# A change to a kernel

A Trainium2 kernel in Tile. Each change is traced through the code before it is run; then its result is given, and at the end why.

## The inputs

From the reference program:

~~~python
D_MODEL = 1024
BATCH = 1
SEQ = 2048
DEPTH = 1
D_MIX = D_MODEL
GDN_HEADS = 4
GDN_DK = 128
GDN_DV = 128
GDN_CHUNK = 64
CONV_K = 4
A_LOG_MIN = 1.0
A_LOG_MAX = 8.0
DIFF_HEADS = 4
DIFF_D = 64
ROPE_THETA = 10000.0
Q_BLOCK = 128
LAMBDA_STD = 0.1
EPS = 1e-6
SUBLN_EPS = 1e-5
GDN_QK = GDN_HEADS * GDN_DK
GDN_V = GDN_HEADS * GDN_DV
DIFF_QK = DIFF_HEADS * 2 * DIFF_D
DIFF_V = DIFF_HEADS * 2 * DIFF_D
SPLIT_SIZES = (GDN_QK, GDN_QK, GDN_V, GDN_V, GDN_HEADS, GDN_HEADS,
               DIFF_QK, DIFF_QK, DIFF_V, DIFF_V)
D_IN_PROJ = sum(SPLIT_SIZES)
CONV_CH = 2 * GDN_QK + GDN_V
kernel_name = "hybrid_gdn_diffattn_parallel_heads"
_drawn_inputs = setup_inputs
def setup_inputs(seed: int = 0) -> dict:
    key = jax.random.key(seed)
    ks = jax.random.split(key, 16)
    nrm = lambda k, shape, std: jax.random.normal(k, shape, jnp.float32) * std
    return {
        "x": jax.random.normal(ks[0], (BATCH, SEQ, D_MODEL), jnp.float32),
        "w_norm": 1.0 + nrm(ks[1], (DEPTH, D_MODEL), 0.02),
        "w_in": nrm(ks[2], (DEPTH, D_MODEL, D_IN_PROJ), D_MODEL ** -0.5),
        "conv_w": nrm(ks[3], (DEPTH, CONV_K, CONV_CH), CONV_K ** -0.5),
        "a_log": jnp.log(jax.random.uniform(ks[4], (DEPTH, GDN_HEADS), jnp.float32, A_LOG_MIN, A_LOG_MAX)),
        "dt_bias": nrm(ks[5], (DEPTH, GDN_HEADS), 0.1),
        "gdn_norm_w": 1.0 + nrm(ks[6], (DEPTH, GDN_DV), 0.02),
        "q_norm_w": 1.0 + nrm(ks[7], (DEPTH, DIFF_D), 0.02),
        "k_norm_w": 1.0 + nrm(ks[8], (DEPTH, DIFF_D), 0.02),
        "lambda_q1": nrm(ks[9], (DEPTH, DIFF_D), LAMBDA_STD),
        "lambda_k1": nrm(ks[10], (DEPTH, DIFF_D), LAMBDA_STD),
        "lambda_q2": nrm(ks[11], (DEPTH, DIFF_D), LAMBDA_STD),
        "lambda_k2": nrm(ks[12], (DEPTH, DIFF_D), LAMBDA_STD),
        "subln_w": 1.0 + nrm(ks[13], (DEPTH, 2 * DIFF_D), 0.02),
        "w_out": nrm(ks[14], (DEPTH, D_MIX, D_MODEL), D_MIX ** -0.5),
    }
def setup_inputs(seed=0):
    import zlib
    import numpy as np
    out = dict(_drawn_inputs(seed))
    spreads = {}
    factors = {'w_norm': 2.973,
     'dt_bias': 8.0,
     'gdn_norm_w': 27.946,
     'q_norm_w': 8.0,
     'k_norm_w': 8.0,
     'lambda_q1': 28.092,
     'lambda_k1': 42.113,
     'lambda_k2': 26.976,
     'subln_w': 34.266,
     'lambda_q2': 8.0}
    for name, (base, spread) in spreads.items():
        noise = np.random.default_rng([zlib.crc32(name.encode()), seed]).standard_normal(out[name].shape)
        drawn = base * np.exp(spread * noise) if base else spread * noise
        out[name] = __import__('jax').numpy.asarray(drawn.astype(out[name].dtype))
    for name, factor in factors.items():
        out[name] = (out[name] * factor).astype(out[name].dtype)
    return out
~~~

## The kernel

This version passes the check below. Parts that the changes do not touch are left out, as marked.

~~~python
import math
from contextlib import ExitStack
import concourse.bass as bass
import concourse.tile as tile
from concourse import mybir
from concourse._compat import with_exitstack
F32 = mybir.dt.float32
F32R = mybir.dt.float32r
BF16 = mybir.dt.bfloat16
AF = mybir.ActivationFunctionType
ALU = mybir.AluOpType
AX = mybir.AxisListType
PSUM = bass.MemoryType.PSUM
DRAM = bass.MemoryType.DRAM
P = 128
S = 2048
D = 1024
KT = D // P
H = 4
EPS = 1e-6
SUBLN_EPS = 1e-5
FLT_MAX = 3.4028234e38
LAM_INIT = 0.8 - 0.6 * math.exp(-0.3 * 0)
COL_QA, COL_KA, COL_VA, COL_ZA, COL_BA = 0, 512, 1024, 1536, 2048
COL_QB, COL_KB, COL_VB, COL_ZB = 2056, 2568, 3080, 3592
HALF = 1024
TB = 512
NC = S // P
class Flow:
    class Engine:
        def __init__(self, flow, engine, name):
            self.flow, self.engine, self.name = flow, engine, name
# ... lines 33 to 77 left out
        self.end, self.t, self.last = 0.0, 0.0, None
# ... lines 79 to 82 left out
    def signal(a, b):
        if a is None:
            return 0
        if a == b:
            return {"DVE": 130, "ACT": 150, "POOL": 100}.get(a, 0)
        return 280 if b == "PE" else 200 if a == "PE" else 80 if a == "POOL" else 160
    def after(self, b):
        return self.end + self.signal(self.last, b)
    def op(self, engine, ns, reads=()):
        if engine != self.last:
            self.t = self.after(engine)
            self.last = engine
        elif self.wrote in reads:
            self.t = max(self.t, self.after(engine))
        s = max(self.free[engine], self.t)
        if self.lock:
            for a, b in self.locks["POOL" if engine == "DVE" else "DVE"]:
                if a <= s < b:
                    s = b
            self.locks[engine] = self.locks[engine][-7:] + [(s, s + ns)]
        self.free[engine] = s + ns
        self.busy[engine] += ns
        self.end = max(self.end, s + ns)
    def mm(self, out, lhsT, rhs, **kw):
        n = math.prod(rhs.shape[1:])
        rows, parts = {F32: (2, 2)}.get(lhsT.dtype, (1, 1))
        share = 0.5 if lhsT.dtype == F32R and lhsT.shape[0] == 64 else 1
        mode = tuple(128 if d > 64 else 64 if d > 32 else 32 for d in (lhsT.shape[0], lhsT.shape[-1]))
        if mode != self.mode:
            self.op("PE", 93)
            self.mode = mode
        ns = rows * n / 2.4 + (4 if parts > 1 else 11 if n < 512 else 16)
        self.passes(parts, max(ns * share, 52), (lhsT.shape[-1] / 1.2 + 2) * share)
        return self.nc.tensor.matmul(out=out, lhsT=lhsT, rhs=rhs, **kw)
    def passes(self, parts, ns, load):
        self.op("PE", max(0, load - self.under) + (parts - 1) * max(ns, load) + ns)
        self.under = ns
    def tr(self, out, in_, identity):
        if self.mode != (128, 128):
            self.op("PE", 93)
            self.mode = (128, 128)
        self.passes(1, 110, 109)
        return self.nc.tensor.transpose(out=out, in_=in_, identity=identity)
    def dma(self, out, in_, run=1024, by="SP", **kw):
        if by == "SP":
            if len(self.dmas) > 7:
                self.free["SP"] = max(self.free["SP"], self.dmas[-8])
            self.op("SP", 475)
        else:
            self.op(by, 60)
            self.end += 415
        s = max(self.free["DMA"], self.end + 650)
        self.free["DMA"] = s + 4 * math.prod(out.shape) / 250 * (2 if run < 512 else 1)
        (self.nc.sync if by == "SP" else self.nc.scalar).dma_start(out=out, in_=in_, **kw)
        if by == "SP":
            self.dmas.append(self.free["DMA"] + 1200)
        return self.free["DMA"] + 1200
    def ring(self, name, n, t=0.0):
        self.rings[name] = [t] * n
    def release(self, name):
        self.rings[name].append(self.after("PE"))
    def pick(self, **cost):
        return min(cost, key=lambda e: max(self.free[e], self.after(e)) + cost[e])
    def on(self, name):
        return {"ACT": self.scalar, "DVE": self.vector, "POOL": self.gpsimd}[name]
    def add(self, gen, priority):
        self.streams.append([priority, 0.0, gen, "PE", None, None])
    def step(self, s, start):
        self.end, self.t, self.last, self.wrote = start, start, None, None
        self.stream = s
        ring, held = s[5], False
        if ring is not None:
            held = ring[0] == "+"
            ring = ring.lstrip("+")
            q = self.rings[ring]
            q.remove(min(q))
        for y in s[2]:
            engine, wait, cond, s[5] = y if len(y) == 4 else (*y, None)
            s[3], s[4] = engine, cond
            if wait is None:
                wait = self.signal(self.last, engine)
            s[1] = wait if callable(wait) else max(start, self.end + wait)
            break
        else:
            self.streams.remove(s)
        if ring is not None and not held:
            self.release(ring)
    def run(self):
        for s in list(self.streams):
            self.step(s, 0.0)
        while self.streams:
            best = None
            for s in self.streams:
                if s[4] is not None and not s[4]():
                    continue
                start = s[1]() if callable(s[1]) else s[1]
                if s[3] == "PE":
                    start += self.slack
                start = max(start, self.free[s[3]])
                if s[5] is not None:
                    q = self.rings.get(s[5].lstrip("+"))
                    if not q:
                        continue
                    start = max(start, min(q))
                key = (round(start / 100), s[0])
                if best is None or key < best[0]:
                    best = (key, s, start)
            assert best is not None, "no piece can go on"
            self.step(best[1], best[2])
@with_exitstack
def hybrid_kernel(ctx: ExitStack, tc: tile.TileContext, x, w_norm, w_in, conv_w, a_log, dt_bias,
# ... lines 194 to 200 left out
    const = ctx.enter_context(tc.tile_pool(name="const", bufs=1))
    dram = ctx.enter_context(tc.tile_pool(name="dram", bufs=1, space=DRAM))
    def r(ap):
        return ap.bitcast(F32R)
    def f(ap):
        return ap.bitcast(F32)
    gdx = [dram.tile([4, P, H, 4, P], F32, name=f"gdx{i}") for i in range(4)]
    l_s = [dram.tile([8, P, H, 192], F32, name=f"l_s{i}") for i in range(2)]
    d_s = [dram.tile([P, 2, 1024], F32, name=f"d_s{i}") for i in range(2)]
    qk_s = [[dram.tile([P, 2, S], F32, name=f"qk{i}_{h}") for h in range(H)] for i in range(2)]
    v_s = [[dram.tile([S, 2 * P], F32, name=f"v{i}_{j}") for j in range(2)] for i in range(2)]
    za_s = dram.tile([S, 512], F32, name="za_s")
    zb_s = [dram.tile([P, S], F32, name=f"zb_s{h}") for h in range(H)]
    o_s = dram.tile([P, 2 * H, S], F32, name="o_s")
    part = dram.tile([S, D], F32, name="part")
    hx_s = [[dram.tile([P, KT, TB], F32, name=f"hx{i}_{j}") for j in range(2)] for i in range(2)]
    fl = Flow(nc)
    mm, tr, dma = fl.mm, fl.tr, fl.dma
    act, dve, pool = fl.scalar, fl.vector, fl.gpsimd
    PE, AC, DV, PO, SP = (("PE", None, None), ("ACT", None, None), ("DVE", None, None), ("POOL", None, None),
                          ("SP", None, None))
    NOW = -5000
    ident = const.tile([P, P], F32, name="ident")
    mhalf = const.tile([P, 1], F32, name="mhalf")
    nc.vector.memset(mhalf, -0.5)
    phalf = const.tile([P, 1], F32, name="phalf")
    nc.vector.memset(phalf, 0.5)
    hist = const.tile([P, 12, 3], F32, name="hist")
    nc.vector.memset(hist, 0.0)
    le_blk = const.tile([P, P + 4], F32, name="le_blk")
    le, blk = le_blk[:, :P], le_blk[:, P:]
    gt = const.tile([P, P], F32R, name="gt")
    cw = const.tile([P, 4, 12], F32, name="cw")
    gnw = const.tile([P, P], F32, name="gnw")
    sub = const.tile([P, 1], F32, name="sub")
    dtb = const.tile([P, H], F32, name="dtb")
    alog = const.tile([P, H], F32, name="alog")
    lams = const.tile([P, 2], F32, name="lams")
    wqk = const.tile([P, 2, 64], F32, name="wqk")
    wng = const.tile([P, 2, 64], F32, name="wng")
    ab = const.tile([P, NC, 8], F32, name="ab")
    lsc = const.tile([P, 2], F32, name="lsc")
    lrec = [const.tile([P, 2, 2], F32, name=f"lrec{i}") for i in range(2)]
    eps_s = const.tile([P, 1], F32, name="eps_s")
    thr = const.tile([P, 1], F32, name="thr")
    names = ("beta", "nbeta", "eg", "neg_eg", "egr", "egl", "ghi", "glo", "sv", "iv")
    stat = [{n: const.tile([P, H, 8], F32, name=f"{n}{i}") for n in names} for i in range(2)]
    tmp = [const.tile([P, H, 8], F32, name=f"tmp{i}") for i in range(3)]
    le_ = const.tile([P, 2], F32, name="le_")
    negl = const.tile([P, 1], F32, name="negl")
    sg = const.tile([P, 1], F32, name="sg")
    ea = const.tile([P, H], F32, name="ea")
    c_done = [0]
    T_C = 9000
    pl, pr_ = ExitStack(), ExitStack()
    def tp_(stack, name, side, bufs=1, **kw):
        return stack.enter_context(tc.tile_pool(name=name, bufs=bufs, side=side, reuse_waits="tile", **kw))
    wk = tp_(pl, "wk", "left")
    wp = tp_(pl, "wp", "left", 2)
    hn = tp_(pl, "hn", "left", 2)
    ps_i = tp_(pl, "ps_i", "left", 3, space=PSUM)
    ps_x = tp_(pl, "ps_x", "left", 2, space=PSUM)
    ga = tp_(pr_, "ga", "right")
    ps_g = tp_(pr_, "ps_g", "right", 3, space=PSUM)
    for name, n in (("I", 3), ("X", 2), ("G", 3)):
        fl.ring(name, n)
    def bcast(src):
        return src[0:1, :].to_broadcast([P, src.shape[1]])
    def consts():
        yield "SP", T_C, None
        dma(out=gnw, in_=bcast(gdn_norm_w))
        c_done[0] = 1
        t0 = ga.tile([P, 1024], F32, name="fsX", tag="fsX")
# ... lines 274 to 278 left out
        todo += [(lamv[:, i], bcast(w)) for i, w in enumerate((lambda_q1, lambda_k1, lambda_q2, lambda_k2))]
        todo += [(wqk[:, 0], bcast(q_norm_w)), (wqk[:, 1], bcast(k_norm_w))]
        yield "PE", (lambda: t_c), None, "G"
        tp = ps_g.tile([P, P], F32, name="psg")
        tr(out=tp[:, :48], in_=ct[:48], identity=ident[:48, :48])
        yield DV
        dve.tensor_copy(out=cw.rearrange("p i c -> p (i c)"), in_=tp[:, :48])
        c_done[0] = 2
        for o, i in todo:
            yield "SP", NOW, lambda: n_xl[0] >= XC
            t_c = dma(out=o, in_=i)
        yield SP
        fl.op("SP", 475)
        nc.sync.dma_start(out=sub, in_=subln_w[0].rearrange("(p o) -> p o", o=1), allow_slow_non_contiguous=True)
        yield "DVE", (lambda: t_c + 2000), None
        dve.tensor_copy(out=gt, in_=gt_)
        dve.tensor_scalar(out=sub, in0=sub, scalar1=1.0 - LAM_INIT, scalar2=None, op0=ALU.mult)
        for i in range(2):
            dve.tensor_tensor(out=lamp[:, i], in0=lamv[:, 2 * i], in1=lamv[:, 2 * i + 1], op=ALU.mult)
# ... lines 298 to 301 left out
    GA, GD_, GQ, GV, GZ = range(5)
# ... lines 303 to 307 left out
    passes = [(0, g_za[::-1] + g_gd), (1, g_za[::-1] + g_gd + g_at + g_zb), (0, g_at + g_zb)]
    groups = [(ip, half, kind, arg) for ip, (half, gs) in enumerate(passes) for kind, arg in gs]
    def cols(kind, arg):
        if kind == GA:
            return [(COL_ZA + 256 * arg, 256)] + ([(COL_BA, 8)] if arg == 0 else [])
        if kind == GD_:
            return [((COL_QA, COL_KA, COL_VA)[c] + h * P, P) for c, h in arg]
        if kind == GQ:
            return [(COL_QB + arg * P, P), (COL_KB + arg * P, P)]
        return [((COL_VB if kind == GV else COL_ZB) + 256 * arg, 256)]
    NW, NX5, NXB, NTI, NLR = 264, 3, 2, 5, 4
    W = {}
    w_done = [0]
    HX = {}
    x_ready = [{} for _ in range(6)]
    x_used = [0] * 6
    t_wr, t_wd = [0.0, 0.0], [0.0] * len(groups)
    def w_stream():
        for gi, (ip, half, kind, arg) in enumerate(groups):
            rng = cols(kind, arg)
            n = sum(c for _, c in rng)
            if gi == 1:
                fl.stream[0] = 2
            wrs = []
            for kh in range(2):
                yield "SP", (lambda: t_wr[kh]), lambda: n_xl[0] >= (1 + kh, XW)[gi] if gi < 2 else True
                wr = wk.tile([P, 4, NW], F32, name="wr", bufs=2)
                o = 0
                for c0, c in rng:
                    t = dma(out=wr[:, :, o:o + c],
                            in_=w_in[kh * 512:(kh + 1) * 512, c0:c0 + c].rearrange("(k p) c -> p k c", p=P))
                    o += c
                wrs.append((wr, t))
            wh = wl = None
            for kh in range(2):
                wr, t = wrs[kh]
                k4 = slice(kh * 4, kh * 4 + 4)
                yield "SP", NOW, lambda: w_done[0] > gi - 2
                t = max(t, t_wd[gi - 2] if gi > 1 else 0)
                e = min(("ACT", 96 + 3.3 * n), ("DVE", 69 + 2.1 * n), key=lambda a: max(fl.free[a[0]], t) + a[1])[0]
                yield e, (lambda: t), None
                if kh == 0:
                    wh = wp.tile([P, KT, NW], F32R, name="wh")
                    wl = wp.tile([P, KT, NW], F32R, name="wl")
                if e == "ACT":
                    act.activation(wh[:, k4, :n], wr[:, :, :n], AF.Copy)
                else:
                    dve.tensor_copy(out=wh[:, k4, :n], in_=wr[:, :, :n])
                e = WL[gi * 2 + kh] if gi < 2 else fl.pick(DVE=4.2 * n, POOL=8.5 * n)
                yield e, None, None
                fl.on(e).tensor_tensor(out=wl[:, k4, :n], in0=wr[:, :, :n], in1=f(wh[:, k4, :n]), op=ALU.subtract)
                t_wr[kh] = fl.after("SP")
                W[gi] = (wh, wl, *W.get(gi, ())[2:], fl.after("PE"))
    t_xu = [0.0] * 6
    XW = 8
    XC = 8
    WL = ("DVE", "DVE", "DVE", "DVE")
    PX = (2, 0)
    live5, t_5, t_wn, n_xl = [0], [0.0], [], [0]
    wnb = []
    xq, x_buf = {}, [(0.0, "wk")] * NXB
    def x_load():
        for n in range(16):
            def best():
                b = x_buf + ([(t_5[0], "ga")] if live5[0] < NX5 else [])
                return min(b) if b else None
            yield "SP", (lambda: best()[0]), best
            bf = best()
            if bf[1] == "wk":
                x_buf.remove(bf)
                xt = wk.tile([P, D], F32, name="xt", bufs=NXB)
            else:
                live5[0] += 1
                xt = ga.tile([P, D], F32, name="x5", bufs=NX5)
            n_xl[0] += 1
            t_x = []
            for hs in ([slice(0, TB), slice(TB, D)] if n == 0 else [slice(0, D)]):
                t_x.append(dma(out=xt[:, hs], in_=x[n * P:(n + 1) * P, hs]))
            xq[n] = (xt, t_x[0], bf[1])
            if n == 0:
                for i in range(2):
                    wnb.append(wk.tile([P, TB], F32, name="wnb", tag=f"t1_{i}"))
                    t_wn.append(dma(out=wnb[i], in_=bcast(w_norm)[:, i * TB:(i + 1) * TB]))
                dma(out=ident, in_=c_ident)
    xs = {}
    def warm():
        z = ga.tile([P, TB], BF16, name="fsT", tag="fsT")
        nc.gpsimd.memset(z, 0.0)
        ps = ps_g.tile([P, TB], F32, name="psg")
        for _ in range(N_WARM):
            nc.tensor.matmul(out=ps, lhsT=z[:, :P], rhs=z, start=True, stop=True)
    N_WARM = 14
    def x_scale(par, of):
        for n in range(par, 16, of):
            early = n < 8
            yield "ACT", (lambda: xq[n][1]), (lambda: n in xq and n_xs[0] == n), "G" if early else "X"
            n_xs[0] += 1
            xt, t_x, kind = xq.pop(n)
            junk = ps_g.tile([P, TB], F32, name="psg") if early else ps_x.tile([P, TB], F32, name="tp")
            ssq = wk.tile([P, 2], F32, name=f"ssqx{par}")
            for i in range(2):
                if i and n == 0:
                    yield "ACT", (lambda: t_x + 4 * P * TB / 360), None
                act.activation(junk, xt[:, i * TB:(i + 1) * TB], AF.Square, scale=D ** -0.5,
                               accum_out=ssq[:, i:i + 1])
            yield PO
            rs = wk.tile([P, 1], F32, name=f"rsx{par}")
            pool.tensor_scalar(out=rs, in0=ssq[:, 0:1], scalar1=ssq[:, 1:2], scalar2=EPS, op0=ALU.add, op1=ALU.add)
            pool.tensor_tensor(out=rs, in0=rs, in1=mhalf, op=ALU.pow)
            t_r, t_s = fl.after("DVE"), []
            for i in range(2):
                yield "DVE", (lambda: max(t_r, t_wn[i])), None
                hs = slice(i * TB, (i + 1) * TB)
                dve.scalar_tensor_tensor(out=xt[:, hs], in0=xt[:, hs], scalar=rs, in1=wnb[i], op0=ALU.mult,
                                         op1=ALU.mult)
                t_s.append(fl.after("PE"))
                xs[n] = (xt, t_s, kind)
    n_xs, n_xt = [0], [0]
    def x_split(par, of):
        for n in range(par, 32, of):
            inst, t, kh = n // 8, n // 2 % 4, n % 2
            yield ("PE", (lambda: max(xs[n // 2][1][n % 2], t_xu[inst - 2] if inst > 1 else 0, t_hx[inst - 2] if inst > 1 else 0)),
                   (lambda: n // 2 in xs and len(xs[n // 2][1]) > n % 2 and n_xt[0] == n and (inst < 2 or x_used[inst - 2])), "+X")
            n_xt[0] += 1
            xt, _, kind = xs[n // 2]
            if inst not in HX:
                HX[inst] = (hn.tile([P, KT, TB], F32R, name="hh"), hn.tile([P, KT, TB], F32R, name="hl"))
            hh, hl = HX[inst]
            tp = ps_x.tile([P, 4, P], F32, name="tp")
            for k in range(4):
                tr(out=tp[:, k], in_=xt[:, (kh * 4 + k) * P:(kh * 4 + k + 1) * P], identity=ident)
            if kh and kind == "wk":
                x_buf.append((fl.after("SP"), kind))
            elif kh:
                live5[0] -= 1
                t_5[0] = max(t_5[0], fl.end)
            tk = (slice(None), slice(kh * 4, kh * 4 + 4), slice(t * P, (t + 1) * P))
            yield AC
            act.activation(hh[tk], tp, AF.Copy)
            yield DV
            dve.tensor_tensor(out=hl[tk], in0=tp, in1=f(hh[tk]), op=ALU.subtract)
            fl.release("X")
            x_ready[inst][t] = max(x_ready[inst].get(t, 0), fl.after("PE"))
            if kh:
                xs.pop(n // 2)
                x_done.add((inst, t))
    x_done = set()
    def hx_store():
        for i in range(2):
            yield "SP", (lambda: max(x_ready[i].values())), lambda: all((i, t) in x_done for t in range(4))
            for kh in range(2):
                for j in range(2):
                    yield "SP", NOW, lambda: w_done[0] >= HXW + 3 * (4 * i + 2 * kh + j) // 4
                    t_hx[i] = dma(out=hx_s[i][j][:, kh * 4:kh * 4 + 4], in_=f(HX[i][j][:, kh * 4:kh * 4 + 4]))
    t_hx = [0.0] * 2
    HXW = 2
    x_late = [0.0] * 6
    def hx_load():
        for i in range(2):
            yield "SP", (lambda: max(t_xu[i + 2], t_hx[i])), lambda: x_used[i + 2]
            hx = (hn.tile([P, KT, TB], F32, name="hh"), hn.tile([P, KT, TB], F32, name="hl"))
            HX[i + 4] = tuple(r(h[:, :, :]) for h in hx)
            for kh in range(2):
                for j in range(2):
                    yield "SP", NOW, None
                    t = dma(out=hx[j][:, kh * 4:kh * 4 + 4], in_=hx_s[i][j][:, kh * 4:kh * 4 + 4])
                if kh == 0:
                    x_ready[i + 4] = {n: t for n in range(4)}
                x_late[i + 4] = t
            x_done.update((i + 4, n) for n in range(4))
    epi = []
    def in_jobs():
        jobs = []
        for gi, (ip, half, kind, arg) in enumerate(groups):
            for tb in range(2):
                if kind == GA and (arg == 0 or gi == 0):
                    js = [[t] for t in range(4)]
                elif kind in (GA, GQ, GV):
                    js = [[2 * t, 2 * t + 1] for t in range(2)]
                else:
                    js = [c for c in range(2)]
                jobs += [(gi, tb, what) for what in js]
        last = [gi for gi in range(len(groups) - 1) if groups[gi + 1][0] != groups[gi][0]] if SWAP else []
        return sorted(jobs, key=lambda a: (a[0], 0) if a[0] not in last and a[0] + 1 not in last else
                      (a[0] + (a[0] + 1 in last) - 1, a[1]))
    SWAP = True
    def in_proj():
        KS = 2
        jobs = in_jobs()
        g_end = {gi: n for n, (gi, _, _) in enumerate(jobs)}
        x_end = {groups[gi][0] * 2 + tb: n for n, (gi, tb, _) in enumerate(jobs)}
        for ji, (gi, tb, what) in enumerate(jobs):
            ip, half, kind, arg = groups[gi]
            inst = ip * 2 + tb
            tok_major = isinstance(what, list)
            need = what if tok_major else range(4)
            yield ("PE", (lambda: max(W[gi][2], *(x_ready[inst][t] for t in need))),
                   (lambda: gi in W and all((inst, t) in x_done for t in need)), "+I")
            ps = ps_i.tile([P, 512], F32, name="psi")
            wh, wl = W[gi][:2]
            hh, hl = HX[inst]
            n = NW if kind == GA and arg == 0 else 256
            first = True
            for it, t in enumerate(what if tok_major else [what]):
                for k0 in range(0, KT, KS):
                    if not first:
                        if k0 == KT // 2:
                            yield "PE", (lambda: max(x_late[inst], W[gi][3])), lambda: len(W[gi]) == 4
                        else:
                            yield "PE", NOW, None
                    first = False
                    for k in range(k0, k0 + KS):
                        st, sp = k == 0, k == KT - 1
                        if tok_major:
                            o = ps[:, it * 256:it * 256 + n]
                            ts_ = slice(t * P, (t + 1) * P)
                            mm(out=o, lhsT=hh[:, k, ts_], rhs=wh[:, k, :n], start=st, stop=False)
                            mm(out=o, lhsT=hh[:, k, ts_], rhs=wl[:, k, :n], start=False, stop=False)
                            mm(out=o, lhsT=hl[:, k, ts_], rhs=wh[:, k, :n], start=False, stop=sp)
                        else:
                            cs_ = slice(t * P, (t + 1) * P)
                            mm(out=ps, lhsT=wh[:, k, cs_], rhs=hh[:, k], start=st, stop=False)
                            mm(out=ps, lhsT=wh[:, k, cs_], rhs=hl[:, k], start=False, stop=False)
                            mm(out=ps, lhsT=wl[:, k, cs_], rhs=hh[:, k], start=False, stop=sp)
            epi.append((ps, ip, half, tb, kind, arg, what, fl.end))
            if x_end[inst] == ji:
                x_used[inst] = 1
                t_xu[inst] = fl.end
            if g_end[gi] == ji:
                w_done[0] = gi + 1
                t_wd[gi] = fl.after("ACT")
    n_epi = [0]
    n_conv, t_conv = [[0] * H for _ in range(3)], [[0.0] * H for _ in range(3)]
# ... lines 541 to 545 left out
    NJ = len(in_jobs())
    def epilogue(par, of):
        t_f = 0.0
        for n in range(par, NJ, of):
            yield "ACT", -5000, lambda: len(epi) > n
            ps, ip, half, tb, kind, arg, what, t_end = epi[n]
            epi[n] = None
            t0 = half * 8 + tb * 4
            ts_ = slice(t0 * P, (t0 + 4) * P)
            raw = lambda shape, dt=F32: wk.tile(shape, dt, name=f"raw{par}")
            acc = lambda shape, dt=F32: wk.tile(shape, dt, name=f"acc{par}")
            yield "ACT", (lambda: max(t_end + 200, t_f)), lambda: (c_done[0] > (kind == GD_) + 2 * (kind in (GQ, GZ))
                                                                     and (kind != GQ or ip in tabs))
            if kind == GA:
                nt = len(what)
                tt = t0 + what[0]
                zt = acc([P, 2 * nt, P])
                act.activation(zt.rearrange("p a b -> p (a b)"), ps[:, :256 * nt], AF.Silu)
                t_z = fl.end
                if arg == 0:
                    yield "DVE", NOW, None
                    dve.tensor_copy(out=ab[:, tt, :], in_=ps[:, 256:264])
                    n_ab[half] += 1
                fl.release("I")
                yield "POOL", (lambda: t_z + 160), None
                pool.tensor_tensor(out=zt, in0=zt, in1=gnw[:, None, :].to_broadcast([P, 2 * nt, P]), op=ALU.mult)
                yield "SP", None, None
                t_f = dma(out=za_s[tt * P:(tt + nt) * P, 256 * arg:256 * (arg + 1)].rearrange("(t p) c -> p t c", p=P),
                    in_=zt.rearrange("p (t a) b -> p t (a b)", t=nt))
                n_za[half][arg] += nt
            elif kind == GD_:
# ... lines 577 to 579 left out
                ac = acc([P, TB])
                act.activation(rw[:, 3:], ps, AF.Copy)
                yield AC
                act.activation(ac, ps, AF.Copy, scale=cw[:, 3, ci:ci + 1])
                fl.release("I")
                yield "DVE", None, lambda: n_hist[ci] == half * 2 + tb
# ... lines 586 to 588 left out
                for j in range(3):
                    if j:
                        yield DV
                    dve.scalar_tensor_tensor(out=ac, in0=rw[:, j:j + TB], scalar=cw[:, j, ci:ci + 1], in1=ac,
                                             op0=ALU.mult, op1=ALU.add)
# ... lines 594 to 598 left out
            elif kind == GQ:
# ... lines 600 to 604 left out
                t1 = wk.tile([P, 2, 2, 2, 64], F32, name=f"t1_{par}")
# ... lines 606 to 618 left out
                rq = wk.tile([P, 8], F32, name=f"rqx{par}")
# ... lines 620 to 630 left out
                tp = ps_x.tile([P, 2, 2, P], F32, name="tp")
# ... lines 632 to 670 left out
    def tables():
        for ip, half in ((1, 1), (2, 0)):
            yield "SP", (lambda: t_tab[0]), lambda: c_done[0] == 3 and ((3, 3) in x_done if ip == 1 else n_q[1] == 16)
            cs = wk.tile([P, 2, 8, 32], F32, name="cs", tag="t1_0")
# ... lines 675 to 677 left out
            tabC = wk.tile([P, 8, 2, 64], F32, name="tabC", tag="xt", bufs=NXB)
            tabS = wk.tile([P, 8, 2, 64], F32, name="tabS", tag="xt", bufs=NXB)
# ... lines 680 to 687 left out
    def scalars():
# ... lines 689 to 703 left out
        for half in range(2):
# ... lines 705 to 729 left out
            ps = ps_g.tile([P, 3, 32], F32, name="psg")
# ... lines 731 to 747 left out
    def gdn_decay():
        for n, (sg_, qd, h) in enumerate(a_blocks):
# ... lines 750 to 752 left out
            gm = ga.tile([P, 2, 4, P], F32, name="fsX", tag="fsX")
# ... lines 754 to 758 left out
            pe = ps_g.tile([P, 4, P], F32, name="psg")
# ... lines 760 to 765 left out
            ee = ga.tile([P, 4, P], F32, name="ee", bufs=2)
# ... lines 767 to 773 left out
    def gdn_a(par):
        pr2 = slice(par * 2, par * 2 + 2)
        for n, (sg_, qd, h) in enumerate(a_blocks):
# ... lines 777 to 780 left out
            ql = ga.tile([P, 2, 2, P], F32, name="qk_a", bufs=2)
# ... lines 782 to 784 left out
            qh = ga.tile([P, 2, 2, P], F32R, name="qk_h", bufs=2)
# ... lines 786 to 790 left out
            pk = ps_g.tile([P, 2, 2, P], F32, name="psg")
# ... lines 792 to 803 left out
            AL = ga.tile([P, 2, 320], F32, name="AL", bufs=2)
            L, R, A = AL[:, :, :P], AL[:, :, P:192], AL[:, :, 192:]
            ssk = ga.tile([P, 2], F32, name=f"ssk{par}")
            sn = ga.tile([P, 2], F32, name=f"sn{par}")
# ... lines 808 to 813 left out
            sr = ga.tile([P, 2], F32, name=f"sr{par}")
# ... lines 815 to 837 left out
    def gdn_fs():
        for sg_ in range(2):
            yield "SP", (lambda: t_a[sg_]), lambda: n_a[sg_] == 4 * H
            X = ga.tile([P, 32, 32], F32, name="fsX", tag="fsX")
            T = ga.tile([P, 32, 32], F32, name="fsT", tag="fsT")
            Wf = ga.tile([P, 256], F32, name="fsW", tag="AL", bufs=2)
# ... lines 844 to 863 left out
    def gdn_comp():
        for ib in range(4):
            for hp in range(2):
                yield "SP", (lambda: t_fs[ib // 2]), lambda: n_fs[0] > ib // 2 and n_T[0] >= 8 * ib - 1 + hp
                comp[hp] = ga.tile([P, 2, 4, 2, 32], F32, name=f"comp{hp}")
                for h in range(2 * hp, 2 * hp + 2):
                    for a in range(4):
                        r0 = h * 32 + a * 8 + ib % 2 * 4
                        t_comp[hp] = dma(out=comp[hp][a * 32:(a + 1) * 32, h % 2].rearrange("p c t i -> p (c t) i"),
                                         in_=d_s[ib // 2][r0:r0 + 4].rearrange("c t (j i) -> j (c t) i", i=32), run=32)
                    yield "SP", NOW, None
                n_comp[hp] += 1
    def gdn_load():
        for c in range(NC):
            for hp in range(2):
                yield "SP", (lambda: max(t_a[c // 8], t_5[0])), (lambda: live5[0] < NX5 and n_a[c // 8] == 4 * H
                                                    and min(n_conv[2]) > c // 4)
                t = ga.tile([P, 2, 4, P], F32, name="x5", bufs=NX5)
                live5[0] += 1
                t_x = dma(out=t.rearrange("p h s t -> p (h s t)"),
                          in_=gdx[c // 4][c % 4, :, 2 * hp:2 * hp + 2].rearrange("p h s t -> p (h s t)"))
                x5t[hp, c] = (t, t_x)
    def gdn_b():
        for c, hp in units_b:
            sg_, c8 = c // 8, c % 8
            st = stat[sg_]
            if c not in ssq_t:
                ssq_t[c] = ga.tile([P, 4], F32, name="ssq", bufs=3)
            ssq = ssq_t[c]
            for hh in range(2):
# ... lines 894 to 897 left out
                if hh == 0:
                    kv = ga.tile([P, 2, 2, P], F32, name=f"kv{hp}")
                pk = ps_g.tile([P, 3, P], F32, name="psg")
# ... lines 901 to 913 left out
    LR, live_l, t_l = {}, [0], [0.0]
    Tt, n_T = {}, [0]
    def gdn_load_l():
        for c, hp in units_b:
            yield "SP", (lambda: max(t_a[c // 8], t_l[0])), lambda: live_l[0] < NLR and n_a[c // 8] == 4 * H
            live_l[0] += 1
            t = ga.tile([P, 2, P], F32, name="lr", bufs=NLR)
            LR[hp, c] = (t, dma(out=t, in_=l_s[c // 8][c % 8, :, 2 * hp:2 * hp + 2, 64:192]))
    def gdn_inv():
        yield "POOL", NOW, lambda: n_fs[0] > 0
        z1 = ga.tile([P, 2, 2, 32], F32, name="z1")
        z2 = ga.tile([P, 2, 64], F32, name="z2")
        Tns = [ga.tile([P, 2, 64], F32, name=f"Tn{i}") for i in range(2)]
# ... lines 927 to 930 left out
        for k in range(-1, len(units_b) + 2):
            ua, ub, ud, ue = (unit(k + 1 - i) for i in range(4))
            if ub is not None:
# ... lines 934 to 936 left out
                T = Tt[hp, c] = ga.tile([P, 2, P], F32, name="Ti", bufs=NTI)
# ... lines 938 to 948 left out
            ps = ps_g.tile([P, 2, 224], F32, name="psg")
# ... lines 950 to 997 left out
    def gdn_scan(h):
        St, t_S = None, 0.0
        hp, hh = h // 2, h % 2
        for c in range(NC):
            st, c8 = stat[c // 8], c % 8
            sc = lambda n: st[n][:, h, c8:c8 + 1]
            if St is not None:
                yield "PE", (lambda: t_S), (lambda: (hp, c) in prep), "+G"
                x5, kv = prep[hp, c]
                p4_ = ps_g.tile([P, P], F32, name="psg")
# ... lines 1008 to 1010 left out
                rr = ga.tile([P, P], F32, name=f"rr{h}")
# ... lines 1012 to 1023 left out
            p5_ = ps_g.tile([P, P], F32, name="psg")
            mm(out=p5_, lhsT=T, rhs=rr, start=True, stop=True)
            yield AC
            vh = ga.tile([P, P], F32, name=f"vh{h}")
# ... lines 1028 to 1031 left out
            if c < NC - 1:
                yield "PE", None, None, "+G"
                p7_ = ps_g.tile([P, P], F32, name="psg")
                mm(out=p7_, lhsT=kd, rhs=vh, start=True, stop=True)
                Sn = ga.tile([P, P], F32, name=f"S{h}", bufs=2)
# ... lines 1037 to 1045 left out
            if c not in og_t:
                og_t[c] = ga.tile([P, H, P], F32, name="og")
                sso_t[c] = ga.tile([P, H], F32, name="sso", bufs=2)
            o = og_t[c][:, h]
            p6_ = ps_g.tile([P, 2, P], F32, name="psg")
# ... lines 1051 to 1054 left out
            else:
# ... lines 1056 to 1059 left out
                o1 = ga.tile([P, P], F32, name="o1")
# ... lines 1061 to 1076 left out
    def gdn_out():
        for c in range(NC):
            tok = slice(c * P, (c + 1) * P)
            yield "SP", (lambda: t_out[0]), lambda: n_za[c // 8][0] == 8 and n_za[c // 8][1] == 8
            zt = ga.tile([P, H, P], F32, name="zt", tag="zt")
# ... lines 1082 to 1084 left out
            rs = ga.tile([P, H], F32, name="rs")
# ... lines 1086 to 1098 left out
            po = ps_g.tile([P, H, P], F32, name="psg")
# ... lines 1100 to 1102 left out
            ot = ga.tile([P, H, P], F32, name="ot_b", tag="zt")
# ... lines 1104 to 1109 left out
    B = {}
    def gdn_end():
# ... lines 1112 to 1115 left out
        t = B["pw"].tile([P, TB], F32, name="wr2", bufs=2)[:, :P]
        t_m = dma(out=t, in_=c_mask)
        for n, dt in (("mask", BF16), ("ident", BF16), ("ones", F32)):
            B[n] = B["pw"].tile([P, P], dt, name=f"{n}_b")
# ... lines 1120 to 1136 left out
        fl.tables = {}
        fl.slack = SL1
    SL0, SL1 = 300, 200
    fl.slack = SL0
    NTH = 4
    WAYS = ("AAP", "PAP",)
    EW = (1.1, 1.0, 1.4)
    CB = 2048
    expd = {}
    PR = (4, 3, 1, 0, 2, 1, 0, 0, 6, 3)
    NS = (3, 2, 2, 3)
    LIM = {"T": 2, "O": 1, "P": 2}
    banks = {k: 0 for k in LIM}
    def bank(k):
        banks[k] += 1
        return B["ps"].tile([P, TB], F32, name="psb")
    def unbank(k):
        banks[k] -= 1
        fl.release("B")
    NP0, NP1, NK, NV, NQ = 5, 3, 5, 4, 2
    CW, NPS = 2 * TB, 2
    live = [0, 0]
    ptiles, tasks, sums = {}, {}, {}
    KK, QQ, VV, TT = {}, {}, {}, {}
# ... lines 1161 to 1166 left out
    def kv_due(half, h, c):
        return 16 * half + 4 * h + max(0, 2 * c - 4 * half)
    def k_load():
        for n, (half, h, c) in enumerate(kv_chunks):
            yield "SP", (lambda: t_kq[0]), lambda: "kv" in B and n - k_free[0] < NK and u_now[0] >= kv_due(half, h, c) - 3
            ts_ = slice(c * TB, (c + 1) * TB)
            t = B["kv"].tile([P, 2, TB], F32, name="kk", bufs=NK)
            for i in range(2):
                t_k = dma(out=t[:, i], in_=qk_s[i][h][:, 1, ts_])
            KK[half, h, c] = (t, t_k)
    def q_load():
        for u, (h, b) in enumerate(units):
            yield "SP", (lambda: t_kq[0]), lambda: "const" in B and u - q_free[0] < NQ and n_qk[h] == 8
            t = B["pw"].tile([P, 2, 256], F32, name="QQ", bufs=NQ)
            qs = slice(b * 256, (b + 1) * 256)
            for i in range(2):
                t_q = dma(out=t[:, i], in_=qk_s[i][h][:, 0, qs])
            QQ[h, b] = (t, t_q)
    def v_load():
        for n, (half, h, c) in enumerate(kv_chunks):
            yield "SP", (lambda: t_vf[0]), lambda: "kv" in B and n - v_free[0] < NV and u_now[0] >= kv_due(half, h, c) - 2
            ts_ = slice(c * TB, (c + 1) * TB)
            V = []
            for i in range(2):
                t = B["kv"].tile([P, 4, P], F32, name=f"v{i}", bufs=NV)
                t_v = dma(out=t, in_=v_s[i][h // 2][ts_, (h % 2) * P:(h % 2 + 1) * P]
                          .rearrange("(t p) d -> p t d", p=P))
                V.append(t)
            VV[half, h, c] = (V, t_v)
    jobs = [(u, ti, c) for u, (h, b) in enumerate(units) for ti in range(2) for c in range(0, (2 * b + ti) // 4 + 1, 2)]
    n_job = [0]
    def att_scores(par, of):
        for n in range(par, len(jobs), of):
# ... lines 1200 to 1217 left out
            for c in cs_:
                w = min(TB, (qi + 1) * P - c * TB)
                k = KK[half, h, c][0]
                ps = B["ps_s"].tile([P, 2, TB], F32, name="pss")
# ... lines 1222 to 1230 left out
            if c0 == 0:
                for m in range(2):
                    live[m] += 1
                    tasks[i_t, m] = [at.tile([P, 8], F32, name=f"nm{m}", bufs=(NP0, NP1)[m]),
                                     at.tile([P, S], F32, name=f"p{m}", bufs=(NP0, NP1)[m]), 0, 0.0]
                sums[i_t] = at.tile([P, 2], F32, name="sm", bufs=NP1 + 1)
# ... lines 1237 to 1269 left out
    def way_cost(way, w):
        return {"ADd": (190 + .84 * w, 130 + 1.04 * w, 0), "PDd": (0, 130 + 1.04 * w, 150 + 1.66 * w),
                "DDd": (0, 260 + 1.56 * w, 0), "ADP": (190 + .84 * w, 130 + .52 * w, 150 + 2.1 * w),
                "PDP": (0, 130 + .52 * w, 300 + 3.76 * w), "DDP": (0, 260 + 1.04 * w, 150 + 2.1 * w),
                "AAP": (380 + 1.67 * w, 0, 150 + 2.1 * w), "PAP": (190 + .84 * w, 0, 300 + 3.76 * w)}[way]
    def att_combine(par, of):
        for n in range(par, H * NC, of):
# ... lines 1277 to 1280 left out
            sc = at.tile([P, 2], F32, name=f"sc{par}")
# ... lines 1282 to 1318 left out
    def att_tr(par, of):
        for n in range(par, len(steps), of):
            h, b, kp = steps[n]
            yield "PE", (lambda: max(ptiles[h, 2 * b + i][1] for i in range(2))), (
                lambda: n_step[0] == n and live_t[0] < NTH and banks["T"] < LIM["T"]
                and all((h, 2 * b + i) in ptiles for i in range(2))), "+B"
# ... lines 1325 to 1327 left out
            PP = [ptiles[h, 2 * b + i][0] for i in range(2)]
# ... lines 1329 to 1339 left out
            th = at.tile([P, 2, 256], F32R, name="th2", bufs=NTH)
            tl = at.tile([P, 2, 256], F32R, name="tl2", bufs=NTH)
# ... lines 1342 to 1351 left out
    def att_mm():
        for h, b in units:
            for kp in range(b + 1):
# ... lines 1355 to 1358 left out
                V = VV[b // 4, h, kp // 2][0]
# ... lines 1360 to 1375 left out
    def att_norm():
        for n in range(H * 8):
# ... lines 1378 to 1381 left out
            zb = at.tile([P, 256], F32, name="zb", bufs=2)
# ... lines 1383 to 1386 left out
            sq = at.tile([P, 256], F32, name="sq2")
# ... lines 1388 to 1410 left out
    def out_weights():
        for g, n2 in [(g, n2) for g in range(2) for n2 in range(2)]:
            yield "SP", (lambda: t_oh[n2]), lambda: "const" in B and n_oh[n2] == 16 * g
            at = B["pw"]
            woh = at.tile([P, 4, TB], F32R, name=f"woh{n2}")
            wol = at.tile([P, 4, TB], F32R, name=f"wol{n2}")
            ns = slice(n2 * TB, (n2 + 1) * TB)
            for k in range(4):
                yield "SP", (lambda: t_w2[k % 2]), None
                wr = at.tile([P, TB], F32, name="wr2", bufs=2)
                t_w = dma(out=wr, in_=w_out[(g * 4 + k) * P:(g * 4 + k + 1) * P, ns])
                yield "ACT", (lambda: t_w), None
                act.activation(woh[:, k], wr, AF.Copy)
                yield PO
                pool.tensor_tensor(out=wol[:, k], in0=wr, in1=f(woh[:, k]), op=ALU.subtract)
                t_w2[k % 2] = fl.after("SP")
            wo[g, n2] = (woh, wol, fl.after("PE"))
    NO, NX, OLP = 3, 3, 8
    OO = {}
    XR = {}
    t_om, t_xs = [0.0] * 32, [0.0] * 32
    def out_load():
        for n in range(32):
# ... lines 1434 to 1438 left out
            at = B["pw"]
            tok = slice(t * P, (t + 1) * P)
            of_ = at.tile([P, 4, P], F32, name="of", bufs=2)
            t_o = dma(out=of_, in_=o_s[:, g * 4:g * 4 + 4, tok])
            yield "ACT", (lambda: t_o), None
            oh = at.tile([P, 4, P], F32R, name="oh", bufs=NO)
            ol = at.tile([P, 4, P], F32R, name="ol", bufs=NO)
            act.activation(oh, of_, AF.Copy)
            yield PO
            pool.tensor_tensor(out=ol, in0=of_, in1=f(oh), op=ALU.subtract)
            OO[n] = (oh, ol, fl.after("PE"))
    def out_x():
        for n in range(32):
            g, t = n // 16, n % 16
            yield "SP", (lambda: t_xs[n - NX] if n >= NX else 0), (
                lambda: "at" in B and n_part[0] > n - NX and n < n_omm[0] + NX)
            xr = B["at"].tile([P, D], F32, name="xr", bufs=NX)
            XR[n] = (xr, dma(out=xr, in_=(part if g else x)[t * P:(t + 1) * P, :]))
# ... lines 1457 to 1463 left out
    def out_mm():
        for n, n2 in out_jobs:
            g = n // 16
            for k in range(4):
# ... lines 1468 to 1473 left out
                else:
                    yield "PE", NOW, None
                mm(out=ps, lhsT=oh[:, k], rhs=woh[:, k], start=(k == 0), stop=False)
                mm(out=ps, lhsT=oh[:, k], rhs=wol[:, k], start=False, stop=False)
# ... lines 1478 to 1480 left out
            if n2:
                t_om[n] = fl.after("ACT")
                n_omm[0] += 1
            adds.append((n, n2, ps, fl.end))
    def out_add():
        for i in range(64):
            yield "DVE", NOW, lambda: len(adds) > i and adds[i][0] in XR
            n, n2, ps, t_e = adds[i]
            g, t = n // 16, n % 16
            ns = slice(n2 * 512, (n2 + 1) * 512)
            xr, t_x = XR[n]
            yield "DVE", (lambda: max(t_e + 200, t_x)), None
            dve.tensor_tensor(out=xr[:, ns], in0=ps, in1=xr[:, ns], op=ALU.add)
            unbank("P")
            if n2 or n == 31:
                yield SP
                ns = ns if n == 31 else slice(0, D)
                t_xs[n] = dma(out=(out if g else part)[t * P:(t + 1) * P, ns], in_=xr[:, ns])
            if n2:
                n_part[0] += 1
                XR.pop(n)
    NE, NXP = 3, 3
    for h in range(H):
        fl.add(gdn_scan(h), 0)
    fl.add(gdn_b(), 1)
    fl.add(gdn_inv(), 1)
    for gen, prio in ((gdn_load_l(), 0), (gdn_load(), 0), (gdn_fs(), 1), (gdn_comp(), 0), (gdn_decay(), 1), (gdn_a(0), 1), (gdn_a(1), 1), (scalars(), 1), (gdn_out(), 2), (gdn_end(), 0),
                      (w_stream(), 0), (x_load(), 2), *((x_scale(i, NXP), PX[0]) for i in range(NXP)),
                      *((x_split(i, 2), PX[1]) for i in range(2)), (hx_store(), 2), (hx_load(), 0), (consts(), 0), (tables(), 2),
                      (in_end(), 0), (in_proj(), 6)):
        fl.add(gen, prio)
    for par in range(NE):
        fl.add(epilogue(par, NE), 0)
    for gen in (q_load(), k_load(), out_x(), v_load()):
        fl.add(gen, 0)
    for gen, n, prio in ((att_scores, NS[0], PR[0]), (att_exp, NS[3], PR[1]), (att_combine, NS[1], PR[2]), (att_tr, NS[2], PR[3])):
        for par in range(n):
            fl.add(gen(par, n), prio)
    for gen, prio in ((att_mm(), PR[4]), (att_norm(), PR[5]), (out_weights(), PR[6])):
        fl.add(gen, prio)
    for gen, prio in ((out_load(), 0 if OLP else PR[7]), (out_mm(), PR[8]), (out_add(), PR[9])):
        fl.add(gen, prio)
    with tc.manual_schedule():
        warm()
        fl.run()
_INS = ['x', 'w_norm', 'w_in', 'conv_w', 'a_log', 'dt_bias', 'gdn_norm_w', 'q_norm_w', 'k_norm_w',
        'lambda_q1', 'lambda_k1', 'lambda_q2', 'lambda_k2', 'subln_w', 'w_out']
_OUTS = [((1, 2048, 1024), 'float32')]
def _constants(np):
    i = np.arange(P)
    inv = (10000.0 ** (-(np.arange(0, 64, 2, dtype=np.float32)) / np.float32(64)).astype(np.float64)).astype(np.float32)
    ang = (np.arange(S, dtype=np.float32)[:, None] * inv[None, :]).astype(np.float32).astype(np.float64)
    return [
        ("ident", np.eye(P, dtype=np.float32)),
        ("le_blk", np.concatenate([i[:, None] <= i[None, :], i[:, None] // 32 == np.arange(4)[None, :]], 1)
# ... lines 1536 to 1542 left out
def kernel(**inputs):
# ... lines 1544 to 1550 left out
    for name, a in [(n, _np.ascontiguousarray(inputs[n])) for n in _INS] + _constants(_np):
        arrays[f"in_{name}_dram"] = a
        args.append(nc.dram_tensor(f"in_{name}_dram", a.shape, _mybir.dt.from_np(a.dtype), kind="ExternalInput").ap())
    for i, (shape, dtype) in enumerate(_OUTS):
        dt = _mybir.dt.from_np(_np.dtype(dtype))
        args.append(nc.dram_tensor(f"out_{i}_dram", shape, dt, kind="ExternalOutput").ap())
    with _tile.TileContext(nc) as tc:
        hybrid_kernel(tc, *args)
    r = _run(nc, [arrays], core_ids=[0])
    got = tuple(r.results[0][f"out_{i}_dram"] for i in range(len(_OUTS)))
    return got[0]
~~~

## The check

Each version is built for the chip and then run in the instruction-level simulator with its race detector on. The run must end, and the outputs must be finite and agree with the reference within bounds. A version can fail by a data race, a semaphore race, a deadlock, NaN or inf, wrong values, a read of memory that it has not written, or a refusal by the build. The simulator fills memory that was never written with NaN and refuses most reads of bytes that still belong to an earlier tile. Tile gives a tile its slot at its first write; tiles of one tag take their slots in the order in which the code first writes them, while other ready work may be reordered; a deadlock over slots is found when the kernel is built.

## Change 1, to the kernel above

~~~diff
--- before.py
+++ after.py
@@ -213,7 +213,7 @@
     zb_s = [dram.tile([P, S], F32, name=f"zb_s{h}") for h in range(H)]
     o_s = dram.tile([P, 2 * H, S], F32, name="o_s")
     part = dram.tile([S, D], F32, name="part")
-    hx_s = [[dram.tile([P, KT, TB], F32, name=f"hx{i}_{j}") for j in range(2)] for i in range(2)]
+    hx_s = [dram.tile([P, KT, TB], F32, name=f"hx{i}") for i in range(2)]
     fl = Flow(nc)
     mm, tr, dma = fl.mm, fl.tr, fl.dma
     act, dve, pool = fl.scalar, fl.vector, fl.gpsimd
@@ -285,7 +285,7 @@
         dve.tensor_copy(out=cw.rearrange("p i c -> p (i c)"), in_=tp[:, :48])
         c_done[0] = 2
         for o, i in todo:
-            yield "SP", NOW, lambda: n_xl[0] >= XC
+            yield "SP", NOW, lambda: n_xl[0] >= XC and w_done[0] >= 2
             t_c = dma(out=o, in_=i)
         yield SP
         fl.op("SP", 475)
@@ -369,9 +369,9 @@
     def x_load():
         for n in range(16):
             def best():
-                b = x_buf + ([(t_5[0], "ga")] if live5[0] < NX5 else [])
+                b = x_buf + ([(t_5[0], "ga")] if live5[0] < NX5 - (n > 7) else [])
                 return min(b) if b else None
-            yield "SP", (lambda: best()[0]), best
+            yield "SP", (lambda: best()[0]), lambda: best() if n < 8 or w_done[0] >= 3 else None
             bf = best()
             if bf[1] == "wk":
                 x_buf.remove(bf)
@@ -393,10 +393,18 @@
     def warm():
         z = ga.tile([P, TB], BF16, name="fsT", tag="fsT")
         nc.gpsimd.memset(z, 0.0)
+        zw.append(z)
         ps = ps_g.tile([P, TB], F32, name="psg")
         for _ in range(N_WARM):
             nc.tensor.matmul(out=ps, lhsT=z[:, :P], rhs=z, start=True, stop=True)
+    def warm2():
+        yield "PE", NOW, lambda: n_xt[0] > 1, "G"
+        ps = ps_g.tile([P, TB], F32, name="psg")
+        for _ in range(12):
+            fl.op("PE", 215)
+            nc.tensor.matmul(out=ps, lhsT=zw[0][:, :P], rhs=zw[0], start=True, stop=True)
     N_WARM = 14
+    zw = []
     def x_scale(par, of):
         for n in range(par, 16, of):
             early = n < 8
@@ -454,26 +462,40 @@
     x_done = set()
     def hx_store():
         for i in range(2):
-            yield "SP", (lambda: max(x_ready[i].values())), lambda: all((i, t) in x_done for t in range(4))
-            for kh in range(2):
-                for j in range(2):
-                    yield "SP", NOW, lambda: w_done[0] >= HXW + 3 * (4 * i + 2 * kh + j) // 4
-                    t_hx[i] = dma(out=hx_s[i][j][:, kh * 4:kh * 4 + 4], in_=f(HX[i][j][:, kh * 4:kh * 4 + 4]))
+            for k in range(0, KT, 2):
+                yield "POOL", (lambda: max(*x_ready[i].values(), t_5[0])), (
+                    lambda: all((i, t) in x_done for t in range(4)) and live5[0] < NX5
+                    and w_done[0] >= HXW + 3 * (4 * i + k // 2) // 4)
+                live5[0] += 1
+                t = ga.tile([P, 2, TB], F32, name="x5", bufs=NX5)
+                pool.tensor_tensor(out=t, in0=f(HX[i][0][:, k:k + 2]), in1=f(HX[i][1][:, k:k + 2]), op=ALU.add)
+                yield SP
+                t_hx[i] = dma(out=hx_s[i][:, k:k + 2], in_=t)
+                live5[0] -= 1
+                t_5[0] = max(t_5[0], t_hx[i])
     t_hx = [0.0] * 2
     HXW = 2
     x_late = [0.0] * 6
     def hx_load():
         for i in range(2):
             yield "SP", (lambda: max(t_xu[i + 2], t_hx[i])), lambda: x_used[i + 2]
-            hx = (hn.tile([P, KT, TB], F32, name="hh"), hn.tile([P, KT, TB], F32, name="hl"))
-            HX[i + 4] = tuple(r(h[:, :, :]) for h in hx)
+            hh = hn.tile([P, KT, TB], F32R, name="hh")
+            hx = hn.tile([P, KT, TB], F32, name="hl")
+            t_l = []
             for kh in range(2):
-                for j in range(2):
+                if kh:
                     yield "SP", NOW, None
-                    t = dma(out=hx[j][:, kh * 4:kh * 4 + 4], in_=hx_s[i][j][:, kh * 4:kh * 4 + 4])
+                t_l.append(dma(out=hx[:, kh * 4:kh * 4 + 4], in_=hx_s[i][:, kh * 4:kh * 4 + 4]))
+            for kh in range(2):
+                k4 = slice(kh * 4, kh * 4 + 4)
+                yield "ACT", (lambda: t_l[kh]), None
+                act.activation(hh[:, k4], hx[:, k4], AF.Copy)
+                yield DV
+                dve.tensor_tensor(out=r(hx[:, k4]), in0=hx[:, k4], in1=f(hh[:, k4]), op=ALU.subtract)
                 if kh == 0:
-                    x_ready[i + 4] = {n: t for n in range(4)}
-                x_late[i + 4] = t
+                    x_ready[i + 4] = {n: fl.after("PE") for n in range(4)}
+                x_late[i + 4] = fl.after("PE")
+            HX[i + 4] = hh, r(hx[:, :, :])
             x_done.update((i + 4, n) for n in range(4))
     epi = []
     def in_jobs():
@@ -487,10 +509,12 @@
                 else:
                     js = [c for c in range(2)]
                 jobs += [(gi, tb, what) for what in js]
-        last = [gi for gi in range(len(groups) - 1) if groups[gi + 1][0] != groups[gi][0]] if SWAP else []
-        return sorted(jobs, key=lambda a: (a[0], 0) if a[0] not in last and a[0] + 1 not in last else
-                      (a[0] + (a[0] + 1 in last) - 1, a[1]))
-    SWAP = True
+        new = [gi for gi in range(len(groups)) if gi and groups[gi - 1][0] != groups[gi][0]]
+        two = {}
+        for gi in new:
+            for g in (gi, gi - 2):
+                two[g] = two[g + 1] = g
+        return sorted(jobs, key=lambda a: (two[a[0]], a[1]) if a[0] in two else (a[0], 0))
     def in_proj():
         KS = 2
         jobs = in_jobs()
@@ -1511,6 +1535,7 @@
         fl.add(gen, prio)
     for par in range(NE):
         fl.add(epilogue(par, NE), 0)
+    fl.add(warm2(), 0)
     for gen in (q_load(), k_load(), out_x(), v_load()):
         fl.add(gen, 0)
     for gen, n, prio in ((att_scores, NS[0], PR[0]), (att_exp, NS[3], PR[1]), (att_combine, NS[1], PR[2]), (att_tr, NS[2], PR[3])):
~~~

### Trace

1. The diff, hunk by hunk.
 - `hx_s`: two DRAM tiles [P, KT, TB] replace four.
 - `consts`: each `todo` load also waits for `w_done[0] >= 2`.
 - `x_load`: for n > 7 the `x5` bound drops from 3 to 2, and n >= 8 waits for `w_done[0] >= 3`.
 - `warm` keeps `z` in `zw`; `warm2` adds 12 bf16 matmuls into a `psg` bank under ring "G".
 - `hx_store`: a GpSimd add of hh and hl into an `x5` tile [P, 2, TB], then a DMA; four pieces per instance.
 - `hx_load`: one DMA load into tag `hl`, an ACT copy to `hh` (F32R), and an in-place DVE subtract.
 - `in_jobs`: pairs (first of pass, next) and (last two of a pass) are ordered by tb.
 - `warm2` is added as a stream.

2. `hx_s`. Stores cover `hx_s[i][:, k:k + 2]` for k = 0, 2, 4, 6, all eight planes. Loads read planes 0-3 and 4-7. Loading needs `x_used[i + 2]`, the end of pass 1 for that half; the last store is gated at `w_done` 7. Every byte read is written first, and the DRAM tile carries the dependency.

3. `consts`. Can the new gate starve the path to `w_done` = 2? Groups 0 and 1 are the two GA groups. Their epilogue needs `c_done[0] > 0`, set after the `gnw` load, ahead of the gate. Transposes need `ident`, loaded in `x_load` at n == 0. `cw` and `c_done[0] = 2` also precede the loop. Only GQ and GZ ask for `c_done` above 2. The gate opens. The wait conditions of `scalars` are left out.

4. `x_load`. Does `w_done` = 3 need x tile 8 or later? Groups 0-2 belong to pass 0, half 0, so inst 0 and 1; `inst = n // 8` with two steps per tile makes these tiles 0-7. Weights for group 1 need `n_xl[0] >= 8`, reached after n = 7 with no new gate. The first GD group's own matmuls need no constant from `todo`. No cycle. The condition `best() if n < 8 ...` returns a tuple or None, as needed, and it and the start function see the current n.

5. `x5` slots, three of 4 KiB. x tiles [P, 1024], store tiles [P, 2, 512] and `gdn_load` tiles all hold 4096 bytes per partition. Can four be live? `hx_store` increments in the step whose condition tested `live5[0] < NX5`, and decrements only after its DMA is emitted. `x_load` and `gdn_load` test and increment in one step too; x tiles decrement after the last transposes. So at most three are between first write and last access in program order.
 Can the store be starved? Tiles 8-15 stop at `live5` = 2, while tiles 0-7 are freed by inst 0 and 1 splits. A slot stays open until `gdn_load` starts, which wants `min(n_conv[2]) > 0` and `n_a`, late in or after pass 0.
 Out-of-order freeing: a store tile may die while older x tiles live. Tag `psg` already mixes held "+G" tiles with short ones, so slots come from a free pool, not a strict rotation.

6. `hx_store` against reuse of `hn`. HX[2] takes a slot of HX[0], two per tag. If a store reading HX[0] were emitted after the first write of HX[2], the slot wait could close a cycle; `x_split` tests `x_used[inst - 2]` and uses `t_hx` only as a time. Thresholds `2 + 3 * (4 * i + k // 2) // 4` are 2, 2, 3, 4 for i = 0 and 5, 5, 6, 7 for i = 1.
 Taking six GD groups (twelve channel blocks, apparently in pairs), pass 0 is groups 0-7, ordered (6,0), (7,0), (6,1), (7,1) at its end. `x_used[0]` comes after (7,0) with `w_done` = 6, two groups past the last threshold of i = 0. `x_used[1]` comes after (7,1), while the last store opens at the end of (6,1): two 24-matmul jobs earlier, about 10 us. One piece costs an add of 1024 elements and a 0.5 MiB DMA. HX[3] is also written only after all eight splits of inst 2, since `n_xt[0] == n`. The margin is a schedule margin, not a stated condition; POOL lag could eat it, but the order comes out right on these numbers.

7. Operands of the store. GpSimd reads two F32 bitcasts in SBUF and writes SBUF F32: legal, no PSUM. The DMA is plain F32 on SP; it waits on the add through the tile. The `max(*x_ready[i].values(), t_5[0])` call with an empty dict would be an error, but `run` tests `s[4]()` first and `step` only stores the callable.

8. `hx_load`. For i = 0, `x_used[2]` means every matmul on HX[2] is emitted, so both slots can free. DMA writes `hx[:, 0:4]` and `[:, 4:8]`; ACT writes `hh` halves; DVE writes `r(hx[:, k4])` from the same addresses and `f(hh[:, k4])`. The in-place form has identical input and output patterns, so no partial overlap arises, and both SBUF inputs start at partition 0. The subtraction waits for the ACT copy, and the ACT read precedes the DVE write by that dependency.
 Values: hh + hl reproduces the normalised input to about fp32 rounding, and the second split gives hh and hl of the same kind. `HX[i + 4]` is set before `x_done.update`, so `in_proj` cannot look it up early; `x_ready` and `x_late` are set before as well.

9. `in_jobs` and weights. `new` holds the first groups of passes 1 and 2. For the first, g = 8 and 6 give pairs (8,9) and (6,7). The removed SWAP key gave (6,7) key 6 also; only the pair opening each pass is new. Weight tags hold two. W[8] is gated by `w_done > 6`, met at (6,1); W[9] by `w_done > 7`, met at (7,1). Thus (8,0), (9,0), (8,1), (9,1) run with both present. W[10] waits for 8 to end at (8,1), when the 8 slot has its last reader. (8,0) and (9,0) need inst 2 alone, so inst 3 can still be splitting.
 For one GD channel block tb 0 still precedes tb 1, as `n_hist[ci] == half * 2 + tb` requires. The closing pair of pass 1 and opening pair of pass 2 follow the same counts, and inst 4 needs `x_used[2]`, set at the end of the tb 0 half of the closing pair.

10. `warm2`. Does `z` outlive the gap? It has tag `fsT`, one slot; the printed next user is `T` in `gdn_fs`, gated by `n_a[sg_] == 4 * H`, far beyond `n_xt[0] > 1`. `zw` is filled by `warm()` before `fl.run()`. Its `psg` tile is counted by ring "G" and released when the generator ends. All 12 matmuls write 512 fp32, one bank, `start=True`, and nothing reads it. The neighbouring transposes write `ps_x` banks, so the clear of bits touches no open group; PE order handles writes within the bank. The Trainium skill's PSUM page limits a `first_mm` clear to the written bank and quadrants, which fits.

11. Weighing. No fault is certain. The riskiest new access is the POOL read of HX[1] in the last store against HX[3] taking that slot; `w_done` 7 before `x_used[1]`, plus the eight inst 2 splits, closes it with a timing margin. Next is the shared `x5` tag, closed by `live5`. Deadlock is the main residual, and a pass is the forecast.

Verdict before the run: it passes the check (chance of passing: 82 in 100).

### Result

The version passed the check.

## Why change 1 passed

A near version deadlocked:

~~~text
DeadlockException: Deadlock detected!
Tile hh_1994 (needed by I-2017, InstActivation from kernel.py::66) is waiting for a slot of tag 'hh' (without tag= or offset=, a tile's tag is its name) of pool 'hn' (bufs=2); all of that tag's slots are held by hh_209, hh_418.
Tile tp_2036 (needed by I-2037, InstMatmult from kernel.py::125) is waiting for a slot of tag 'tp' (without tag= or offset=, a tile's tag is its name) of pool 'ps_x' (bufs=2); all of that tag's slots are held by tp_1996, tp_2003.
[cut]
~~~

From that version to this one (the hunks that bear on the fault; 4 others are left out):

~~~diff
--- before.py
+++ after.py
@@ -370,7 +370,7 @@
         for n in range(16):
             def best():
-                b = x_buf + ([(t_5[0], "ga")] if live5[0] < NX5 else [])
+                b = x_buf + ([(t_5[0], "ga")] if live5[0] < NX5 - (n > 7) else [])
                 return min(b) if b else None
-            yield "SP", (lambda: best()[0]), best
+            yield "SP", (lambda: best()[0]), lambda: best() if n < 8 or w_done[0] >= 3 else None
             bf = best()
             if bf[1] == "wk":
@@ -457,5 +465,5 @@
             for k in range(0, KT, 2):
                 yield "POOL", (lambda: max(*x_ready[i].values(), t_5[0])), (
-                    lambda: all((i, t) in x_done for t in range(4)) and live5[0] < NX5 and n_xl[0] == 16
+                    lambda: all((i, t) in x_done for t in range(4)) and live5[0] < NX5
                     and w_done[0] >= HXW + 3 * (4 * i + k // 2) // 4)
                 live5[0] += 1
~~~

The store is a reader of `HX[0]`, and `hn` holds two slots per tag. `x_split` may write `HX[2]` once `x_used[0]` is set; nothing there tests the store. If a store piece is emitted after that first write and cannot move ahead of it, the slot never frees.

The near version forced this order. Its store waited for `n_xl[0] == 16`. With `NXB` = 2 and `NX5` = 3, sixteen loads need eleven buffers freed. Tiles 0-7 give eight; the other three come only from splitting tiles 8-10, which writes `HX[2]`. The message matches: `hh_1994` waits for a slot held by `hh_209` and `hh_418`, likely `HX[2]` behind `HX[0]` and `HX[1]`, and the `tp` tiles back up behind that activation.

Here the clause is gone, and `live5[0] < NX5 - (n > 7)` stops tiles 8-15 at two `x5` slots, leaving the third for the store; `w_done[0] >= 3` delays them too. The pieces of `HX[0]` open at `w_done` 2, 2, 3, 4, while `x_used[0]` comes later. Dropping the clause alone, with the bound left at three, would likely starve the store the same way; not run.

The older kernel stored straight from `HX` and needed no `x5` slot. The deciding rule, a slot held until its readers finish, comes from the message and the code.

On a chip. No chip run of this version is shown, and a pass in the simulator leaves that open.

The trace in hindsight. The forecast was right. Steps 5 and 6 decided it: step 6 states the cycle, a store "emitted after the first write of HX[2]", and step 5 finds that tiles 8-15 stop at `live5` = 2, so the store keeps a slot. The thresholds 2, 2, 3, 4 and 5, 5, 6, 7 recount correctly.

Step 3 is false in "Only GQ and GZ ask for `c_done` above 2": `tables` also tests `c_done[0] == 3`. This opens no cycle.

Step 6 took the group count from left-out lines. Step 5's free-pool claim is a guess about the builder, and its `gdn_load` timing rests on left-out counters. The pass settles that the build's order put the last store of `HX[1]` before `HX[3]` was written.

To carry over. When a copy-out is given a staging slot shared with loads, count whether the loads can hold every slot, or the copy's condition can need more loads than there are buffers, until the tile being copied is overwritten.
